# A change to a kernel

A Trainium2 kernel in Tile. Each change is traced through the code before it is run; then its result is given, and at the end why.

## The inputs

From the reference program:

~~~python
D_MODEL = 1024
BATCH = 1
SEQ = 512
DEPTH = 2
MLA_HEADS = 8
MLA_NOPE_DIM = 128
MLA_ROPE_DIM = 64
MLA_V_DIM = 128
MLA_Q_RANK = 384
MLA_KV_RANK = 256
ROPE_THETA = 10000.0
SWA_Q_HEADS = 16
SWA_KV_HEADS = 4
SWA_HEAD_DIM = 64
WINDOW = 128
REL_BUCKETS = 32
REL_MAX_DIST = 128
D_FF = 4 * D_MODEL
BLOCK = 128
LN_EPS = 1e-5
RMS_EPS = 1e-6
kernel_name = 'yoco_mla_swa_sink_t5_deepnorm'
_drawn_inputs = setup_inputs
def setup_inputs(seed: int = 0) -> dict:
    key = jax.random.key(seed)
    ks = jax.random.split(key, 20)
    n_a = DEPTH // 2
    n_b = DEPTH - n_a
    beta = (8 * DEPTH) ** -0.25
    f32 = jnp.float32
    def nrm(k, shape, fan_in, gain=1.0):
        return jax.random.normal(k, shape, f32) * (gain * fan_in ** -0.5)
    in_w = MLA_Q_RANK + MLA_KV_RANK + MLA_ROPE_DIM
    kv_k = nrm(ks[8], (D_MODEL, 1, SWA_KV_HEADS * SWA_HEAD_DIM), D_MODEL)
    kv_v = nrm(ks[9], (D_MODEL, 1, SWA_KV_HEADS * SWA_HEAD_DIM), D_MODEL, beta)
    return {
        'x': jax.random.normal(ks[0], (BATCH, SEQ, D_MODEL), f32),
        'mla_w_in': nrm(ks[1], (n_a, D_MODEL, in_w), D_MODEL),
        'mla_g_q': 1.0 + 0.05 * jax.random.normal(ks[2], (n_a, MLA_Q_RANK), f32),
        'mla_g_kv': 1.0 + 0.05 * jax.random.normal(ks[3], (n_a, MLA_KV_RANK), f32),
        'mla_w_uq': nrm(ks[4], (n_a, MLA_Q_RANK, MLA_HEADS, MLA_NOPE_DIM + MLA_ROPE_DIM), MLA_Q_RANK),
        'mla_w_uk': nrm(ks[5], (n_a, MLA_KV_RANK, MLA_HEADS, MLA_NOPE_DIM), MLA_KV_RANK),
        'mla_w_uv': nrm(ks[6], (n_a, MLA_KV_RANK, MLA_HEADS, MLA_V_DIM), MLA_KV_RANK, beta),
        'mla_w_o': nrm(ks[7], (n_a, MLA_HEADS * MLA_V_DIM, D_MODEL), MLA_HEADS * MLA_V_DIM, beta),
        'kv_w_shared': jnp.concatenate([kv_k, kv_v], axis=1).reshape(D_MODEL, 2 * SWA_KV_HEADS * SWA_HEAD_DIM),
        'swa_w_q': nrm(ks[10], (n_b, D_MODEL, SWA_Q_HEADS * SWA_HEAD_DIM), D_MODEL),
        'swa_sinks': 0.5 * jax.random.normal(ks[11], (n_b, SWA_Q_HEADS), f32),
        'swa_w_o': nrm(ks[12], (n_b, SWA_Q_HEADS * SWA_HEAD_DIM, D_MODEL), SWA_Q_HEADS * SWA_HEAD_DIM, beta),
        'rel_bias': 0.5 * jax.random.normal(ks[13], (REL_BUCKETS, SWA_Q_HEADS), f32),
        'mlp_w_up': nrm(ks[14], (DEPTH, D_MODEL, D_FF), D_MODEL),
        'mlp_w_down': nrm(ks[15], (DEPTH, D_FF, D_MODEL), D_FF, beta),
        'ln_mix_g': 1.0 + 0.05 * jax.random.normal(ks[16], (DEPTH, D_MODEL), f32),
        'ln_mix_b': 0.02 * jax.random.normal(ks[17], (DEPTH, D_MODEL), f32),
        'ln_mlp_g': 1.0 + 0.05 * jax.random.normal(ks[18], (DEPTH, D_MODEL), f32),
        'ln_mlp_b': 0.02 * jax.random.normal(ks[19], (DEPTH, D_MODEL), f32),
    }
def setup_inputs(seed=0):
    import zlib
    import numpy as np
    out = dict(_drawn_inputs(seed))
    spreads = {}
    factors = {'mla_g_q': 8.0, 'mla_g_kv': 8.0, 'mla_w_uk': 2.722, 'swa_sinks': 22.926, 'rel_bias': 4.223}
    for name, (base, spread) in spreads.items():
        noise = np.random.default_rng([zlib.crc32(name.encode()), seed]).standard_normal(out[name].shape)
        drawn = base * np.exp(spread * noise) if base else spread * noise
        out[name] = __import__('jax').numpy.asarray(drawn.astype(out[name].dtype))
    for name, factor in factors.items():
        out[name] = (out[name] * factor).astype(out[name].dtype)
    return out
~~~

## The kernel

This version passes the check below. Parts that the changes do not touch are left out, as marked.

~~~python
import math
from contextlib import ExitStack
import numpy as np
import concourse.bass as bass
from concourse import mybir
F32 = mybir.dt.float32
F32R = mybir.dt.float32r
AF = mybir.ActivationFunctionType
ALU = mybir.AluOpType
PSUM = bass.MemoryType.PSUM
DRAM = bass.MemoryType.DRAM
P = 128
D = 1024
S = 512
NT = S // P
KD = D // P
QR, KVR = 384, 256
H = 8
NOPE, ROPE = 128, 64
FF = 4096
NFF = 4
SQH, SKVH, SHD = 16, 4, 64
GRP = SQH // SKVH
ALPHA = math.sqrt(2.0)
MLA_SCALE = (NOPE + ROPE) ** -0.5
SWA_SCALE = SHD ** -0.5
NEG = -3.0e38
LN_EPS, RMS_EPS = 1e-5, 1e-6
BANDW = 384
POOL_O, POOL_SO = (0, 2), (0, 1, 2, 6, 7)
WARM = 9
ON_POOL = ("w_h", "w_o", "w_sq", "w_so")
# ... lines 33 to 39 stand in the diff
    with ExitStack() as top:
        cp = top.enter_context(tc.tile_pool(name="cp", bufs=1))
        wp = top.enter_context(tc.tile_pool(name="wp", bufs=1))
        xp = top.enter_context(tc.tile_pool(name="xp", bufs=1))
        sp = top.enter_context(tc.tile_pool(name="sp", bufs=1))
        xtok = top.enter_context(tc.tile_pool(name="xtok", bufs=1))
        ps = top.enter_context(tc.tile_pool(name="ps", bufs=1, space=PSUM))
        dr = top.enter_context(tc.tile_pool(name="dr", bufs=1, space=DRAM))
        in_order = [False]
        class Ordered:
            def __init__(self, engine):
                self.engine = engine
            def __getattr__(self, name):
                f = getattr(self.engine, name)
                if not in_order[0]:
                    return f
                return lambda *args, **kw: tc.keep_in_program_order(f(*args, **kw))
        class Engines:
            vector, scalar, gpsimd = Ordered(core.vector), Ordered(core.scalar), Ordered(core.gpsimd)
            def __getattr__(self, name):
                return getattr(core, name)
        nc = Engines()
        n_names = [0]
        lo, hi = slice(0, 64), slice(64, 128)
        def nm(s):
            n_names[0] += 1
            return f"{s}_{n_names[0]}"
        def bank(cols=512, tag="mm", bufs=6):
            return ps.tile([P, cols], F32, tag=tag, bufs=bufs, name=nm(tag), padded_shape=[P, 512])
        def tbank():
            return bank(512, "tr", 2)
        def f32(ap):
            return ap.bitcast(F32)
        def split(dst_h, dst_l, src, engine=None, keep=False):
            high = nc.scalar.activation(dst_h, src, AF.Copy)
            if keep:
                pe(high)
            with behind(state.pop("open", None)):
                low = (engine or nc.vector).tensor_sub(dst_l, src, f32(dst_h))
            if pinned[0] and engine is None:
                pe(low)
            return high, low
# ... lines 82 to 85 left out
        def behind(pair):
            both = ExitStack()
            for ins in pair or ():
# ... lines 89 to 93 left out
        def group(dst, pairs, first=True, last=True, **kw):
            for i, (st, mv) in enumerate(pairs):
# ... lines 96 to 110 left out
        def queue(name, ap, low=nc.vector, after=None):
            index = len(stream)
            def make(pieces=1, between=None):
                cols = ap.shape[-1]
                raw = at_hand.pop(index) if index in at_hand else raw_tile()
                wh, wl = tiles_of_weights()
                for j in range(pieces):
# ... lines 118 to 123 left out
                    with behind((state[after],) if after else None):
                        state["plain"] = split(wh[:, c], wl[:, c], raw[:, c], low)
                return wh, wl
            def fetch(raw):
# ... lines 128 to 130 left out
            fetchers[index] = fetch
            stream.append((name, make))
            off_ring.append(False)
        def aside_of(i):
# ... lines 135 to 138 left out
            pair = mp.tile([P, 2, 1024], F32R, tag=tag, bufs=bufs, name=nm("w_" + tag))
            return pair[:, 0], pair[:, 1]
        mlp_pool = [None]
        def queue_seven(name, key, chunk):
# ... lines 143 to 155 left out
            def grown(a, jp, *more, aside=None):
                wh, wl = tiles_of_weights(aside)
                after = None
                if aside and not early:
                    after = state.pop("plain", None)
                elif (key, a, jp, bool(more)) == ("U", "b", 0, True):
                    after = state.get("s4")
                elif (key, a, more) == ("U", "a", (1, 0)):
                    after = state.pop(("s2", jp), None)
# ... lines 165 to 168 left out
                if more:
# ... lines 170 to 173 left out
                    if aside:
                        later.append(add_more)
# ... lines 176 to 193 left out
            def alone(jp, aside=None):
# ... lines 195 to 197 left out
                with behind(state["plain"] if aside else state.pop("f1", None) if key == "D" else None):
# ... lines 199 to 209 left out
            def add(n, asides=(None, None)):
                for jp, aside in enumerate(asides):
                    make = (lambda jp=jp, aside=aside: of[n](jp, aside)) if aside else (lambda jp=jp: of[n](jp))
                    stream.append((name, make))
                    off_ring.append(aside is not None)
# ... lines 215 to 230 left out
        for h in range(1, H):
            if h == 4:
                queue("w_uv", io["w_uv"][1])
            queue("w_h", io["w_h"][h], nc.gpsimd, {1: "cq", 2: "q", 3: "qr"}.get(h))
# ... lines 235 to 242 left out
        def mlp_stream(l):
            holds.append(len(stream) + 2)
# ... lines 245 to 250 left out
            preloads.append(add["U", 0].preload)
            for i, (which, q, n) in enumerate(steps_of()):
# ... lines 253 to 258 left out
            ends.append(len(stream))
# ... lines 260 to 282 left out
        def weights(name):
# ... lines 284 to 291 left out
            got, wh, wl = ready.pop(i)
# ... lines 293 to 298 left out
        class Feat:
# ... lines 300 to 305 left out
            def turn(self, t):
# ... lines 307 to 316 left out
        def load_x(k, n):
            at = k // 4, slice(k % 4, k % 4 + n)
            src, high, low = xraw[at[0]][:, at[1], :], x0.hs[at[0]][:, at[1], :], x0.ls[at[0]][:, at[1], :]
            if k > 1:
                fetch_x(k, n, nc.sync)
            if k == 0:
                pe(nc.vector.tensor_copy(high, src))
                state["open"] = (nc.vector.tensor_sub(low, src, f32(high)),)
                pe(*state["open"])
                return
            with behind(state["plain"] if k == 1 else None):
                split(high, low, src)
# ... lines 329 to 374 left out
        def load_gb(which, l):
            if which == "mix":
# ... lines 377 to 408 left out
        def layer_norm(t, gb, dst=None, last=False):
# ... lines 410 to 414 left out
            while t == 0 and later:
                with behind((state["rs"],)):
                    later.pop(0)()
# ... lines 418 to 441 left out
        class TokMajor:
# ... lines 443 to 451 left out
            def part(self, t, kp):
                while len(self.w) <= kp:
                    self.w.append(weights(self.name))
                if t not in self.b:
                    self.b[t] = bank()
                self.group(self.b[t], t, kp, self.w[kp])
                self.done.add((t, kp))
                if kp == 3:
                    self.evac(t, slice(0, 512), self.b[t])
            def finish(self, gb=None, dst=None, early=None, gb_at=None):
                for kp in range(4):
                    for t in range(NT):
                        if (t, kp) not in self.done:
                            self.part(t, kp)
                    if kp == gb_at:
                        gb = gb()
                if gb is not None:
                    ws = [weights(self.name) for _ in range(4)]
                    if callable(gb):
                        gb = gb()
                    for t in range(NT):
                        b = bank()
                        for kp in range(4):
                            self.group(b, t, kp, ws[kp])
                        pinned[0] = True
                        with tc.high_priority():
                            self.evac(t, slice(512, D), b)
                        with tc.high_priority():
                            layer_norm(t, gb, dst)
                        prepare(early[t])
                        pinned[0] = False
                        if t in (1, 2):
                            with tc.high_priority():
                                dst.turn(t - 1)
                else:
                    bs = [bank() for _ in range(NT)]
                    for kp in range(4):
                        w = weights(self.name)
                        for t in range(NT):
                            self.group(bs[t], t, kp, w)
                    for t in range(NT):
                        self.evac(t, slice(512, D), bs[t])
        def run_steps(units, ahead, scores, turn, mix, fill, per, lag, rest, todo=()):
            total = sum(f[0] for f in fill)
            n, spent, at = len(units), 0.0, 0
            for u in range(-ahead, n):
                if u + ahead < n:
                    scores(*units[u + ahead])
                target = total * (u + ahead + 1) / (n + ahead)
                while at < len(fill) and (spent < target or fill[at][1] <= u) and fill[at][2] <= u:
                    fill[at][3]()
                    spent += fill[at][0]
                    at += 1
# ... lines 505 to 511 stand in the diff
            for f in fill[at:]:
                f[3]()
            for f in rest:
                f()
            for u in range(n, n + lag):
                if (u - lag) % per == per - 1:
                    mix(units[u - lag][0])
        stats = [None] * NT
        def count(t, c):
            n = 256 if t == NT - 1 else 512
            if stats[t] is None:
                stats[t] = sp.tile([P, D // n, 6], F32, tag="bn", bufs=4, name=nm("bn"), padded_shape=[P, 4, 6])
            for i in range(c.start // n, c.stop // n):
                pin(nc.vector.bn_stats(stats[t][:, i, :], xs[t][:, i * n : (i + 1) * n]))
                if i == 0:
                    m2 = stats[t][:, 0, 2:3]
                    pin(nc.vector.tensor_scalar(m2, m2, LN_EPS * D, None, ALU.add))
        def add_scaled(t, c, b):
            pin(nc.vector.scalar_tensor_tensor(xs[t][:, c], xs[t][:, c], ALPHA, b, ALU.mult, ALU.add))
        def add_plain(t, c, b):
            nc.vector.tensor_add(xs[t][:, c], b, xs[t][:, c])
        def add_scaled_last(t, c, b):
            add_scaled(t, c, b)
            count(t, c)
        def add_last(t, c, b):
            add_plain(t, c, b)
            count(t, c)
        def feat_major(src, w, dst, cols=slice(0, S), ks=range(KD)):
            wh, wl = w
            for k in ks:
                kc = slice(k * P, (k + 1) * P)
                group(dst, three(wh[:, kc], wl[:, kc], src.h(k, cols), src.l(k, cols)), k == 0, k == KD - 1)
        def begin(src, names, evacs, between):
            state["hold"] = first_v + 1
            ws = [weights(name) for name in names]
            def products(half_):
                late = []
                for w, evac in zip(ws, evacs):
                    cols = slice(half_ * 256, half_ * 256 + 256)
                    b = bank(256)
                    feat_major(src, w, b, cols)
                    late.append((evac, cols, b))
                return late
            late = products(0)
            for i, f in enumerate(between):
                with tc.high_priority():
                    src.turn(NT - 2 + i)
# ... lines 559 to 584 left out
        class XFactors(Factors):
# ... lines 586 to 595 left out
            def turn(self, t):
                half_, tk = t // 2, slice(t % 2 * P, (t % 2 + 1) * P)
                if t == NT - 1:
                    self.b = self.scratch()
                    with tc.issue_after(self.low[1].ins):
# ... lines 601 to 604 left out
                for n in range(2):
                    pt = tbank().rearrange("p (a b) -> p a b", a=4)
                    pts.append(pt)
# ... lines 608 to 610 left out
                    if half_ == 0:
                        high = self.part(n + 1, 0)[:, :, tk]
                        nc.scalar.activation(high, pt, AF.Copy)
                    nc.scalar.activation(f32(self.xf[half_][:, n, :, tk]), pt, AF.Copy)
                    if half_ == 0:
                        nc.vector.tensor_sub(self.part(n + 1, 1)[:, :, tk], pt, f32(high))
                if half_ == 1:
# ... lines 618 to 622 left out
                    self.low = split(self.part(5, 0)[:, :, tk], self.part(5, 1)[:, :, tk], self.a[:, :, tk], keep=True)
                if t == NT - 1:
                    for i in (1, 0):
                        tk = slice(i * P, (i + 1) * P)
                        if i == 0:
                            with tc.issue_after(self.low[1].ins):
# ... lines 629 to 631 left out
            def rest(self):
# ... lines 633 to 639 left out
        def mlp(src, gb, dst, mp, layer):
            u2 = [mp.tile([P, 512], F32, name=nm("u2")) for _ in range(2)]
# ... lines 642 to 645 left out
            class Block:
# ... lines 647 to 660 left out
                def up(self, n):
                    w = [weights("up")]
                    if (self.q, n) == (0, 5):
                        src.rest()
                    w.append(weights("up"))
                    for j in range(4):
                        self.up_part(n, j, w[j // 2])
                        if j % 2:
                            self.up_out(n, j // 2)
                            if j == 3:
                                self.up_end(n)
                        if (self.q, n) == (0, 1) and j in (0, 3):
                            with tc.high_priority():
                                src.turn(NT - 2 + j // 3)
                def up_part(self, n, j, w):
                    b = self.bank(("U", {3: 3}.get(n) or own_bank[n]), j // 2)
# ... lines 677 to 684 left out
                def up_end(self, n):
                    done = {6: "a11", 7: "a21", 4: "a22"}.get(n)
                    if done:
                        with behind(state.get("first") if self.q == 0 and n in (7, 4) else None):
                            nc.scalar.activation(self.g[done], self.g[done], AF.Relu)
                            nc.scalar.activation(self.g[done], self.g[done], AF.Square)
                def up_out(self, n, i):
                    pairs = slice(2 * i, 2 * i + 2)
                    of = lambda key: self.banks[("U", key), i].rearrange("p (a b) -> p a b", a=2)
                    first = state.get("first") if self.q == 0 and n in (7, 4) else None
# ... lines 695 to 698 left out
                    elif n == 2:
                        with behind(state.pop("s4", None) if i == 1 else None):
# ... lines 701 to 714 left out
                def factor(self, n):
                    f = mp.tile([P, 2, 4, 256], F32R, tag="fac", bufs=3, name=nm("fac"))
                    g = [self.g.get(a) for a in ("a11", "a12", "a21", "a22")]
                    pair = split(f[:, 0], f[:, 1], self.down.sum(n, *g))
                    if (self.q, n) == (0, 1):
                        state["f1"] = state["first"] = pair
                    self.fac[n] = f
                def down_(self, n):
                    w = [weights("down") for _ in range(2)]
                    f = self.fac.pop(n)
                    key = {3: 5}.get(n) or own_bank[n]
# ... lines 726 to 738 left out
                def down_out(self, n, t, b):
                    add = add_scaled if self.q == 0 else add_plain
                    if n == 1 and self.q == 0:
                        nc.vector.tensor_copy(u2[t], b)
                    elif n in (1, 6):
                        nc.vector.tensor_add(u2[t], b, u2[t])
# ... lines 745 to 754 left out
            class LastBlock(Block):
# ... lines 756 to 761 left out
                def fetch(self, n):
# ... lines 763 to 770 left out
                        for m in (1, 5, 6) if n == 1 else (n,):
                            self.raw[m] = [quad[:, 2 * jp : 2 * jp + 2] for jp in range(2)]
                    for jp in range(2):
                        pe(nc.sync.dma_start(self.raw[n][jp], of[jp]))
                def grow(self, n, r, c):
                    for jp in range(2):
                        nc.gpsimd.dma_start(self.raw[n][jp], self.chunk(r, c, jp), accum_op=ALU.add)
                def high(self, n, jp):
                    if n in (5, 3):
                        pair = tiles_of_weights()
                    else:
                        both = xp.tile([P, 2, 1024], F32R, tag="xt", bufs=8, name=nm("wx"))
                        pair = both[:, 0], both[:, 1]
                    self.w[n][jp] = pair
                    nc.scalar.activation(pair[0], self.raw[n][jp].rearrange("p a b -> p (a b)"), AF.Copy)
                def low(self, n, jp, engine):
                    wh, wl = self.w[n][jp]
                    engine.tensor_sub(wl, self.raw[n][jp].rearrange("p a b -> p (a b)"), f32(wh))
                def sum_up(self, n):
                    self.vs = getattr(self, "vs", {})
                    self.vs[n] = self.down.sum(n, *[self.g.get(a) for a in ("a11", "a12", "a21", "a22")])
                def factor_high(self, n):
                    if n in (1, 2, 4, 6):
                        self.sum_up(n)
                    self.fac[n] = f = mp.tile([P, 2, 4, 256], F32R, tag="fac", bufs=3, name=nm("fac"))
                    nc.scalar.activation(f[:, 0], self.vs[n], AF.Copy)
                def factor_low(self, n):
                    f = self.fac[n]
                    nc.vector.tensor_sub(f[:, 1], self.vs[n], f32(f[:, 0]))
                def into_bank(self, key, t, src):
                    nc.scalar.activation(self.bank(("D", key), t), src, AF.Copy)
                def copy_out(self, key, t, to):
                    nc.scalar.activation(to, self.bank(("D", key), t), AF.Copy)
                def times(self, n, t, key):
                    self.product(self.bank(("D", key), t), self.fac[n], t, self.w[n], False)
                def tops(self, t):
                    nc.vector.tensor_add(xs[t][:, lows], self.bank(("D", 2), t), u2[t])
                    count(t, lows)
# ... lines 809 to 815 stand in the diff
                    self.mv[t] = mv = sp.tile([P, 2], F32, tag="mv", bufs=4, name=nm("mv"))
                    nc.vector.bn_aggr(mv, stats[t])
                    stats[t] = None
                    self.r[t] = rsqrt_of(mv[:, 1:2])
                def centre(self, t):
                    x = xs[t]
                    nc.vector.scalar_tensor_tensor(x, x, self.mv[t][:, 0:1], self.gb[0], ALU.subtract, ALU.mult)
                def scale(self, t):
                    nc.scalar.activation(xs[t], xs[t], AF.Copy, scale=self.r[t])
                def shift(self, t):
                    nc.gpsimd.tensor_add(xs[t], xs[t], self.gb[1])
                    if dst is None:
                        pe(nc.sync.dma_start(out[t * P : (t + 1) * P, :], xs[t]))
                def low_right(self, t):
                    take(2 + t, highs, self.bank(("D", 1), t))
                    count(2 + t, highs)
                def low_left(self, t, i=0, n=1):
                    c = slice(i * 512 // n, (i + 1) * 512 // n)
                    b = self.ends[t, i]
                    self.product(b, self.fac[4], t, self.w[4], False, c)
                    nc.vector.tensor_add(xs[2 + t][:, c], b, u2[t][:, c])
                    count(2 + t, c)
                def fill_end(self, t, i=0, n=1):
                    c = slice(i * 512 // n, (i + 1) * 512 // n)
                    self.ends[t, i] = b = bank(512 // n)
                    nc.scalar.activation(b, xs[2 + t][:, c], AF.Copy)
                def run(self, gb):
                    plan = []
                    def at(time, f, *args):
                        plan.append((time, len(plan), lambda: f(*args)))
                    def up_half(n, i):
                        w = weights("up")
                        for j in (2 * i, 2 * i + 1):
                            self.up_part(n, j, w)
                    def vectors():
                        self.gb = gb()
                    pool, vector = nc.gpsimd, nc.vector
                    state["hold"] = state["next"]
                    end = dst is None
                    for i, (n, start) in enumerate(((6, -17.3), (7, -11.5), (4, -5.8))):
                        for half_ in range(2):
                            at(start + 2.9 * half_, up_half, n, half_)
                            at(start + 2.9 * half_ + 3.1, self.up_out, n, half_)
# ... lines 859 to 877 stand in the diff
                    at(-5.9, self.low, 2, 0, pool)
                    at(-5.0, self.low, 2, 1, pool)
                    at(-5.9, self.fetch, 4)
                    at(-4.8, self.up_end, 7)
                    at(-4.0, self.factor_low, 2)
# ... lines 883 to 894 stand in the diff
                    at(3.2, self.sum_up, 5)
                    at(4.5, self.factor_high, 5)
                    at(5.4, self.times, 2, 0, 2)
                    at(5.5, self.factor_low, 5)
                    at(5.5, self.copy_out, 1, 0, u2[0])
                    at(6.2, self.copy_out, 1, 1, u2[1])
                    at(6.3, self.grow, 6, 1, 1)
                    at(6.7, self.sum_up, 3)
                    for jp in range(2):
                        at(6.8 + jp, self.high, 3, jp)
                    at(8.2, self.times, 2, 1, 2)
                    for t in range(2):
                        at(8.9, self.into_bank, 5, t, xs[t][:, highs])
                    at(9.1, self.tops, 0)
                    at(10.1, self.factor_high, 3)
                    at(10.2, self.low, 3, 0, vector)
                    at(10.3, self.low, 3, 1, vector)
                    at(10.4, self.fetch, 7)
                    at(10.9, self.times, 5, 0, 5)
                    for jp in range(2):
                        at(11.2 + jp, self.high, 4, jp)
                    at(12.9, self.factor_low, 3)
                    at(13.3, self.factor_high, 6)
# ... lines 918 to 934 stand in the diff
                    at(19.7, self.copy_out, 5, 0, xs[0][:, highs])
                    at(19.8, self.factor_low, 7)
                    at(20.4, self.fill_end, 0)
                    at(20.9, self.low, 4, 0, vector)
                    at(20.9, self.low, 4, 1, vector)
                    at(21.8, self.times, 6, 0, 1)
                    at(22.0, self.copy_out, 5, 1, xs[1][:, highs])
                    for i in range(1 + end):
                        at(22.1, self.fill_end, 1, i, 1 + end)
                    at(22.6, self.factor_high, 4)
# ... lines 945 to 953 stand in the diff
                    at(30.2, self.copy_out, 1, 0, u2[0])
                    at(31.0, self.low_right, 0)
                    at(31.1, self.scale, 1)
                    at(32.1, self.shift, 1)
                    at(32.2, self.low_left, 0)
                    at(34.4, self.moments, 2)
                    at(34.5, self.centre, 2)
                    at(34.6, self.times, 7, 1, 1)
                    at(36.0, self.copy_out, 1, 1, u2[1])
                    at(36.0, self.scale, 2)
                    at(36.1, self.low_right, 1)
                    at(37.1, self.shift, 2)
                    if end:
                        parts = []
                        at(36.2, lambda: parts.extend(last_tokens(self.gb)))
                        for i in range(2):
                            at(38.0 + i, self.low_left, 1, i, 2)
                        at(40.0, lambda: last_norm(self.gb, *parts))
                    else:
# ... lines 973 to 979 stand in the diff
                        at(39.0, self.moments, 3)
                        at(39.1, self.centre, 3)
                        at(39.2, self.scale, 3)
                        at(39.3, self.shift, 3)
                        at(39.4, next_weights, 1)
                    for _, _, f in sorted(plan, key=lambda x: x[:2]):
                        f()
            blocks = [(LastBlock if q == NFF - 1 else Block)(q) for q in range(NFF)]
            last = blocks[NFF - 1]
            steps = list(steps_of())
            at = {}
            for i, (which, q, n) in enumerate(steps):
                if which == "D":
                    i_q = steps.index(("U", q, {1: 6, 2: 2}.get(n, 4)))
                    end = ("U", q + 1, {2: 2, 3: 2}.get(n, 6))
                    i_last = steps.index(end) - 1 if end in steps else len(steps) - 1
                    at.setdefault(i_q if (q, n) == (0, 1) else max(min(i - 2, i_last), i_q), []).append((q, n))
            for i, (which, q, n) in enumerate(steps):
                if which == "U":
                    blocks[q].up(n)
                else:
                    blocks[q].down_(n)
                for q_, n_ in sorted(at.get(i, ()), key=lambda x: [y[2] for y in steps if y[0] == "D" and y[1] == x[0]].index(x[1])):
                    blocks[q_].factor(n_)
            in_order[0] = True
            last.run(gb)
            in_order[0] = False
        sums = {(l, n, jp): dr.tile([P, 1040], F32, name=nm("sums")) for l in range(2) for n in (7, 4) for jp in range(2)}
        def sum_of(l, n, jp):
            return sums[l, n, jp][:, 0:1024].rearrange("p (a b) -> p a b", a=2)
        def sum_quarters(i, l, jp):
            chunk = down(l, NFF - 1)
            if i == 0:
                pe(nc.sync.dma_start(sum_of(l, 7, jp), chunk(1, 1, jp)))
            elif i == 1:
                nc.gpsimd.dma_start(sum_of(l, 7, jp), chunk(0, 1, jp), accum_op=ALU.add)
            elif i == 2:
                pe(nc.sync.dma_start(sum_of(l, 4, jp), sum_of(l, 7, jp)))
            else:
                r = (0, 1)[i - 3]
                nc.gpsimd.dma_start(sum_of(l, 4, jp), chunk(r, 0, jp), accum_op=ALU.add)
        ed = dr.tile([SQH, BANDW], F32, name="ed")
        band = dr.tile([SQH, P, 256], F32, name="band")
        with tc.tile_pool(name="mla", bufs=1) as mp:
# ... lines 1024 to 1036 left out
            cq.append(mp.tile([P, 2, S], F32R, name="cq2"))
# ... lines 1038 to 1057 left out
            def normed_t(nrm, fs, g, dst):
                for f in fs:
# ... lines 1060 to 1062 left out
                    high, low = dst[f] if isinstance(dst[f], tuple) else (dst[f][:, 0, :], dst[f][:, 1, :])
                    state["cq"] = nc.scalar.activation(high, pt, AF.Copy, scale=g[:, f : f + 1])
                    nc.vector.scalar_tensor_tensor(low, pt, g[:, f : f + 1], f32(high), ALU.mult, ALU.subtract)
# ... lines 1066 to 1109 left out
            for t in range(NT):
                with tc.high_priority():
                    kvn.append(normed(kvb[t], KVR))
# ... lines 1113 to 1122 left out
            for t in range(NT):
# ... lines 1124 to 1141 left out
                with tc.high_priority():
                    qn.append(normed(qb[t], QR))
            v_h, v_l = [], []
            def values_in():
                v_h.append(xp.tile([P, NT, S], F32R, tag="xt", bufs=8, name=nm("vh")))
                v_l.append(xp.tile([P, NT, S], F32R, tag="xt", bufs=8, name=nm("vl")))
# ... lines 1148 to 1174 left out
            def pair_rotary(hp):
# ... lines 1176 to 1179 left out
                for j, own in enumerate((lo, hi)):
                    state["qr"] = nc.scalar.activation(qr[j][own, :], pt[own, :], AF.Copy)
                for j, (own, other) in enumerate(((lo, hi), (hi, lo))):
# ... lines 1183 to 1212 left out
            def scores(h, i):
# ... lines 1214 to 1252 left out
            def turn(h, i):
# ... lines 1254 to 1270 left out
                split(
                    pth[:, : i + 1, c], ptl[:, : i + 1, c], pt[:, : (i + 1) * P].rearrange("p (a b) -> p a b", b=P)
                )
            def mix(h):
                vh, vl = v_h[h // 4], v_l[h // 4]
                vc = slice((h % 4) * P, (h % 4 + 1) * P)
                pth, ptl = heads[h]["pt"]
                b = bank()
                for kb in range(NT):
                    c = slice(kb * P, S)
                    group(
                        b[:, c], three(vh[:, kb, vc], vl[:, kb, vc], pth[:, kb, c], ptl[:, kb, c]),
                        kb == 0, kb == NT - 1,
                    )
                split(oh[h // 4][:, h % 4, :], ol[h // 4][:, h % 4, :], b)
            proj = TokMajor(Pair(oh, ol), add_scaled_last, "w_o")
            w1 = []
            def values_first():
                w1.append(weights("w_uv"))
                values_in()
            fill = []
            for h in range(2, H):
                if h == 4:
                    fill.append((0, 99, -9, values_first))
                    for t in range(NT):
                        fill.append((1.3, 17, -9, lambda t=t: values(w1[0], t)))
                fill.append((1.3, 4 * h - AHEAD_S - 1, -9, lambda h=h: head_keys(h)))
                if h % 2 == 0:
                    fill.append((0.9, 4 * h - AHEAD_S - 1, -9, lambda h=h: pair_rotary(h // 2)))
                fill.append((2.0, 4 * h - AHEAD_S - 1, -9, lambda h=h: head_queries(h)))
            fill.append((0, 99, -9, fetch_next))
            fill.append((0, 99, -9, load_x_tokens))
            for t in range(2):
                for kp in range(3):
                    fill.append((1.3, 99, max(8 * kp + 10, 29 * t), lambda t=t, kp=kp: proj.part(t, kp)))
                    if t == kp == 0:
                        fill.append((0, 99, 17, preloads[0]))
            head_keys(1)
            pair_rotary(0)
            state["hold"] = hold
            head_queries(1)
            todo = [lambda i=i, l=l, jp=jp: sum_quarters(i, l, jp) for i in range(5) for l in range(2) for jp in range(2)]
            run_steps([(h, i) for h in range(H) for i in range(NT)], AHEAD_S, scores, turn, mix, fill, NT, 2,
                      [lambda kp=kp: proj.part(2, kp) for kp in range(2)], todo)
        gp = top.enter_context(tc.tile_pool(name="gp", bufs=1))
        def fetch_two(i, room):
            for j in range(2):
                fetchers[i + j](room[:, j, :])
        fetch_two(first_o + 6, gp.tile([P, 2, 1024], F32, tag="gb", bufs=1, name=nm("raw2")))
        gb = lambda: load_gb("mix", 0)
        x2 = Feat()
        with tc.tile_pool(name="mlp0", bufs=1) as mp:
            mlp_pool[0] = mp
            state["hold"] = holds[0]
            x1 = XFactors(mp)
            proj.finish(gb, x1, (0, 2, 0, 2), 1)
            mlp(x1, lambda: load_gb("mlp", 0), x2, mp, 0)
        mlp_pool[0] = None
        with tc.tile_pool(name="swa", bufs=1) as mp:
            khh = [mp.tile([P, S], F32R, name=nm("skh")) for _ in range(SKVH)]
            kll = [mp.tile([P, S], F32R, name=nm("skl")) for _ in range(SKVH)]
            def keys(m, cols, b):
                sides = [(2 * m + a, own, to) for a, own in enumerate((lo, hi)) for to in (lo, hi)]
                for j, own, to in sides:
                    nc.scalar.activation(khh[j][to, cols], b[own, :], AF.Copy)
                for j, own, to in sides:
                    nc.vector.tensor_sub(kll[j][to, cols], b[own, :], f32(khh[j][own, cols]))
            vv, dv = [mp.tile([P, NT - 1, SKVH, P], F32R, name=nm("vv")) for _ in range(2)]
            wv = []
            vb = {}
            room = [z[:, i, :] for z in [mp.tile([P, 2, 256], F32, tag="o", bufs=2, name=nm("vf")) for _ in range(2)] for i in range(2)]
            def values(t, half_):
                if len(wv) <= half_:
                    wv.append(weights("w_v"))
                if half_ == 0:
                    vb[t] = bank(256)
                tk = slice(t * P, (t + 1) * P)
                for k in range(4 * half_, 4 * half_ + 4):
                    wh, wl = wv[half_]
                    c = slice(k % 4 * 256, (k % 4 + 1) * 256)
                    group(vb[t], three(x2.h(k, tk), x2.l(k, tk), wh[:, c], wl[:, c]), k == 0, k == 7)
            def values_out(t):
                heads_of = lambda z: z.rearrange("p (j d) -> p j d", j=4)
# ... lines 1354 to 1388 left out
            def query_parts(m, cols, b):
                if qs[2 * m] is None:
                    qs[2 * m : 2 * m + 2] = [mp.tile([P, S], F32R, tag="q", bufs=4, name=nm("q")) for _ in range(2)]
                for a, (own, other) in enumerate(((lo, hi), (hi, lo))):
# ... lines 1393 to 1397 left out
            def scores(h, _):
# ... lines 1399 to 1404 left out
                for n2 in range(2):
                    b = bank().rearrange("p (a b) -> p a b", a=2)
                    bs.append(b)
# ... lines 1408 to 1444 left out
            def turn(h, _):
# ... lines 1446 to 1462 left out
            def mix(h):
# ... lines 1464 to 1466 left out
                def both(st, high, low):
                    return [(st[:, j, :], high), (st[:, j, :], low)]
                for n2 in range(2):
# ... lines 1470 to 1485 left out
                    low = mp.tile([64, 2, 2, P], F32, tag="low", bufs=1, name=nm("low"))
                    with behind((sinks[min(h + 4, SQH - 1)],) if n2 else None):
                        nc.scalar.activation(low, parts[hi], AF.Copy)
                    for a, to in enumerate((lo, hi)):
                        with behind((recips[min(h + 4, SQH - 1)],) if n2 else None):
                            nc.vector.tensor_add(
                                o[to, n2, :].rearrange("p (n q) -> p n q", n=2),
                                parts[lo, :, a, :], low[:, :, a, :],
# ... lines 1494 to 1498 left out
            fill = []
            for m in range(2, 8):
                for part in range(2):
                    fill.append((2.6, 2 * m - AHEAD_B - 3 + part, -9, lambda m=m, part=part: queries(m, part)))
                if m == 2:
                    for t in range(2, NT):
                        fill.append((2.6, 0, -9, lambda t=t: more_values(t)))
# ... lines 1506 to 1512 left out
            fill.append((0, 11, 11, hold_back))
            for t, kp, u in ((0, 0, 11), (0, 1, 12), (1, 0, 14), (1, 1, 14), (2, 0, 14), (2, 1, 14), (0, 2, 15), (1, 2, 16), (2, 2, 16)):
                if (t, kp) == (0, 1):
                    fill.append((0, 12, 12, fetch_fourth))
                if (t, kp) == (0, 2):
                    fill.append((0, 15, 15, go_on))
                if (t, kp) == (1, 0):
                    fill.append((0, 13, 13, lambda: fetch_two(
                        first_so + 6, xp.tile([P, 2, 1024], F32, tag="xt", bufs=8, name=nm("raw2"))
                    )))
                fill.append((1.3 if t < 2 else 0, u, u, lambda t=t, kp=kp: proj.part(t, kp)))
            fill.append((0, 16, 16, preloads[1]))
# ... lines 1525 to 1531 left out
            run_steps([(h, 0) for h in range(SQH)], AHEAD_B, scores, turn, mix, fill, 2, 2, [])
        gb = lambda: load_gb("mix", 1)
        with tc.tile_pool(name="mlp1", bufs=1) as mp:
# ... lines 1535 to 1634 left out
~~~

## The check

Each version is built for the chip and then run in the instruction-level simulator with its race detector on. The run must end, and the outputs must be finite and agree with the reference within bounds. A version can fail by a data race, a semaphore race, a deadlock, NaN or inf, wrong values, a read of memory that it has not written, or a refusal by the build. The simulator fills memory that was never written with NaN and refuses most reads of bytes that still belong to an earlier tile. Tile gives a tile its slot at its first write; tiles of one tag take their slots in the order in which the code first writes them, while other ready work may be reordered; a deadlock over slots is found when the kernel is built.

## Change 1, to the kernel above

~~~diff
--- before.py
+++ after.py
@@ -33,7 +33,6 @@
 STEPS = "U'1 D5 U'2 D3 U'5 D6 D7 U'3 D4 U'6 U'7 U'4 D'1 D'2"
 FIRST_STEPS, LAST_STEPS = "U'1 U'2 U'5 U'3 U'6 U'7 U'4 D'1 D'2", "U'1 D5 U'2 D3 U'5 D6 D7 U'3 D4"
 AHEAD_S, AHEAD_B = 3, 2
-SUMS_FROM = 4
 C_MASK, C_COS, C_SIN = 0, 512, 768
 C_ALL = 1024
 def build(tc, core, io, out):
@@ -505,7 +504,7 @@
                 if u < 0:
                     continue
                 turn(*units[u])
-                if todo and u >= SUMS_FROM:
+                if todo and u % 3 == 2:
                     todo.pop(0)()
                 if u >= lag and (u - lag) % per == per - 1:
                     mix(units[u - lag][0])
@@ -809,7 +808,6 @@
                 def norm_top(self, t):
                     take(t, highs, self.bank(("D", 1), t))
                     count(t, highs)
-                    self.moments(t)
                 def moments(self, t):
                     self.mv = getattr(self, "mv", {})
                     self.r = getattr(self, "r", {})
@@ -859,19 +857,19 @@
                     for time in (-17.2, -14.3, -11.4):
                         at(time, prepare, 1)
                     at(-17.9, self.fetch, 1)
-                    at(-17.8, self.fetch, 2)
-                    at(-17.7, self.fetch, 3)
+                    at(-12.8, self.fetch, 2)
+                    at(-1.5, self.fetch, 3)
                     at(-16.1, self.high, 1, 0)
                     at(-15.1, self.high, 1, 1)
                     at(-15.0, self.low, 1, 0, pool)
                     at(-14.0, self.low, 1, 1, pool)
                     at(-13.0, self.factor_high, 2)
                     at(-12.9, self.grow, 5, 0, 1)
-                    at(-10.4, self.high, 2, 0)
+                    at(-6.4, self.high, 2, 0)
                     at(-9.2, self.up_end, 6)
                     at(-7.1, self.factor_high, 1)
                     at(-6.0, self.high, 2, 1)
-                    at(-6.0, self.factor_low, 1)
+                    at(-5.4, self.factor_low, 1)
                     for t in range(2):
                         at(-8.0, pool.tensor_sub, xs[t][:, lows], xs[t][:, lows], u2[t])
                         at(-1.0, pool.tensor_sub, xs[2 + t][:, highs], xs[2 + t][:, highs], xs[t][:, highs])
@@ -883,12 +881,12 @@
                     for t in range(2):
                         at(-2.7, self.into_bank, 1, t, u2[t])
                     at(0.1, vectors)
-                    at(-1.4, self.high, 5, 0)
-                    at(-0.3, self.low, 5, 0, pool)
+                    at(1.4, self.high, 5, 0)
+                    at(1.6, self.low, 5, 0, pool)
                     at(0.0, self.times, 1, 0, 1)
-                    at(0.4, self.high, 5, 1)
-                    at(0.5, self.low, 5, 1, pool)
-                    at(1.0, self.up_end, 4)
+                    at(1.5, self.high, 5, 1)
+                    at(1.7, self.low, 5, 1, pool)
+                    at(0.3, self.up_end, 4)
                     at(2.8, self.times, 1, 1, 1)
                     for t in range(2):
                         at(3.1, self.into_bank, 2, t, xs[t][:, lows])
@@ -918,17 +916,17 @@
                     at(13.6, self.times, 5, 1, 5)
                     at(14.0, self.tops, 1)
                     at(15.5, lambda: add_plain(2, highs, self.bank(("D", 5), 0)))
-                    at(14.4, self.high, 7, 0)
-                    at(15.4, self.high, 7, 1)
-                    at(15.5, self.low, 7, 0, pool)
-                    at(16.5, self.low, 7, 1, pool)
+                    at(16.7, self.high, 7, 0)
+                    at(17.7, self.high, 7, 1)
+                    at(19.1, self.low, 7, 0, pool)
+                    at(20.5, self.low, 7, 1, pool)
                     at(16.2, self.factor_low, 6)
                     at(16.3, self.times, 3, 0, 5)
-                    at(16.5, self.high, 6, 0)
+                    at(13.4, self.high, 6, 0)
                     at(17.4, self.sum_up, 7)
-                    at(17.5, self.high, 6, 1)
-                    at(17.8, self.low, 6, 0, pool)
-                    at(18.8, self.low, 6, 1, pool)
+                    at(13.5, self.high, 6, 1)
+                    at(14.7, self.low, 6, 0, pool)
+                    at(16.9, self.low, 6, 1, pool)
                     at(18.6, lambda: add_plain(3, highs, self.bank(("D", 5), 1)))
                     at(18.7, self.factor_high, 7)
                     at(19.0, self.times, 3, 1, 5)
@@ -945,9 +943,11 @@
                     at(23.7, self.factor_low, 4)
                     at(24.5, self.times, 6, 1, 1)
                     at(25.0, self.norm_top, 0)
+                    at(25.1, self.moments, 0)
                     at(26.8, self.centre, 0)
                     at(27.2, self.times, 7, 0, 1)
                     at(28.0, self.norm_top, 1)
+                    at(29.2, self.moments, 1)
                     at(28.1, self.scale, 0)
                     at(29.1, self.shift, 0)
                     at(29.7, self.centre, 1)
@@ -973,7 +973,7 @@
                         def next_weights(n):
                             state["hold"] = max(state["hold"], state["next"])
                             prepare(n)
-                        at(22.7, next_weights, 2)
+                        at(29.8, next_weights, 2)
                         at(33.0, dst.turn, 0)
                         at(37.0, dst.turn, 1)
                         at(38.0, self.low_left, 1)
~~~

### Trace

1. The hunks, in order:
- Constants: `SUMS_FROM = 4` is deleted.
- `run_steps`: the pop condition becomes `u % 3 == 2`. It decides which `sum_quarters` DMAs into the DRAM `sums` tiles are issued.
- `norm_top`: it loses `self.moments(t)`, which touches `stats`, `mv` and `r`.
- First plan hunk: `fetch` 2 and 3 move later (raw tiles), as do `high(2,0)` (tag "xt") and `factor_low(1)`.
- Second plan hunk: both halves of `high`/`low` 5 move later, and `up_end(4)` moves earlier.
- Third plan hunk: `high`/`low` 7 move later, `high`/`low` 6 earlier, so their "xt" tiles swap order.
- Fourth plan hunk: `moments` 0 and 1 become entries of their own.
- Last hunk: `next_weights(2)` moves from 22.7 to 29.8.

2. Does any printed line still use the deleted constant? The only printed use was `if todo and u >= SUMS_FROM:`, which is replaced. That closes.

3. How many sums are popped? The list is `for i in range(5) for l in range(2) for jp in range(2)`, so 5*2*2 = 20 entries. The MLA call passes `[(h, i) for h in range(H) for i in range(NT)]`, so n = 8*4 = 32. `for u in range(-ahead, n)` runs u from -3 to 31, and `if u < 0: continue` skips the first three.
- Before: u = 4..31 gives 28 chances, and all 20 entries are popped.
- After: `u % 3 == 2` holds for u = 2, 5, 8, 11, 14, 17, 20, 23, 26, 29. That is 10 chances with one `todo.pop(0)()` each.

4. Which ten are popped?
- u = 2, 5, 8, 11: i = 0 for (l, jp) = (0,0), (0,1), (1,0), (1,1). These write `sum_of(l, 7, jp)`.
- u = 14, 17, 20, 23: i = 1 for the same four. These accumulate into `sum_of(l, 7, jp)`.
- u = 26, 29: i = 2 for (0,0) and (0,1). These copy `sum_of(0, 7, jp)` to `sum_of(0, 4, jp)`.

Left over are i = 2 for l = 1 (2 entries) and i = 3, 4 for both layers (8 entries), ten in all.

5. Is the rest of `todo` issued elsewhere? After the loop in `run_steps` come `for f in fill[at:]`, `for f in rest` and the trailing `mix` calls; none touches `todo`. Its default is `()`, and the second call, `run_steps([(h, 0) for h in range(SQH)], ..., 2, 2, [])`, passes none. The printed lines following the MLA call are `gp`, `fetch_two`, `gb`, `x2` and the MLP; none pops it. No printed line drains the list.

6. Consequence for layer 1: `sum_of(1, 4, jp)` is written first by `pe(nc.sync.dma_start(sum_of(l, 4, jp), sum_of(l, 7, jp)))` at i = 2 and nowhere else in print. For l = 1 that instruction is never created, nor are its accumulations. The two tiles `sums[1, 4, 0]` and `sums[1, 4, 1]` therefore have no writer.

7. Who reads them? `sums` exists only for n in (7, 4), and `LastBlock` has `at(-5.9, self.fetch, 4)` and `at(10.4, self.fetch, 7)`, whose DMA is `pe(nc.sync.dma_start(self.raw[n][jp], of[jp]))`. The lines choosing `of` are left out. Block 4 has no printed `grow`, and `high(4, jp)` and `low(4, jp)` take `raw[4]` as the complete weight, so the precomputed sum is its evident source. In layer 1 `fetch(4)` then reads DRAM that no instruction wrote.

8. Consequence for layer 0: `sum_of(0, 4, jp)` holds the copy of sum 7 without `chunk(0, 0, jp)` and `chunk(1, 0, jp)`. This is a finite but wrong weight for `low_left` of product 4. It would raise no error by itself.

9. Are the separated moments safe? For t = 0, `norm_top` is at 25.0, `moments` at 25.1, `centre` at 26.8 and `scale` at 28.1. For t = 1 the times are 28.0, 29.2, 29.7 and 31.1. `mv`, `r` and the statistics exist before `centre` and `scale`. No other `count(0, ...)` or `count(1, ...)` falls between. This closes by the sorted plan.

10. Do the raw-tile moves break the shared tile of 1, 5 and 6? The order is `high(1)` -16.1/-15.1, `low(1)` -15.0/-14.0, `grow(5)` -12.9, `high(5)` 1.4/1.5, `low(5)` 1.6/1.7, `grow(6)` 6.3, `high(6)` 13.4/13.5, `low(6)` 14.7/16.9. Each accumulation follows the reads of the former contents, and Tile tracks those dependences.

Block 2 goes `fetch` -12.8, `high` -6.4/-6.0, `low` -5.9/-5.0. Block 3 goes `fetch` -1.5, `high` 6.8/7.8. Fetches 3 and 4 swap allocation order; their tag and slot count are in left-out lines.

11. Can "xt" stall? Its new order is 1, 1, 2, 2, 4, 4, 6, 6, 7, 7 over eight slots. The last two may take the tiles of `w[1]`, whose final use is `times(1, 1, 1)` at 2.8, well before 16.7. Previously block 6 took them. No cycle appears here.

12. Is `up_end(4)` too early? The second `up_out(4, 1)` lies at -5.8 + 2.9 + 3.1 = 0.2, before 0.3, and the first reader of a22 with a printed time after that is `sum_up(5)` at 3.2. `factor_low(1)` at -5.4 follows `factor_high(1)` at -7.1 and precedes `times(1, 0, 1)` at 0.0. `low(7)` ends at 20.5, before `times(7, 0, 1)` at 27.2. These hold. `next_weights(2)` still precedes `next_weights(1)` at 39.4.

13. The ranking puts the missing `todo` entries first: they are missing on every schedule. Layer 1's product-4 sums have no writer at all, which should be met as a read of unwritten DRAM, at build or in simulation. NaN on the way is the near alternative label. Layer 0's incomplete sums would give wrong values even without that. A read of never-written memory is the forecast.

Verdict before the run: it reads memory that it has not written, or goes out of bounds (chance of passing: 3 in 100).

### Result

The version produced NaN or inf.

~~~text
NonfiniteError: sums_30_176 has 131072 nan elements, 100%
~~~

## Trying a fix

Steps 3 to 7 found this fault. The 131072 NaN elements of `sums_30_176` are the 128 x 1024 elements that `sum_of` exposes, none of them written; likely a layer 1 product-4 tile. The ten chances have to issue all 20 entries, so each must issue two.

~~~diff
--- before.py
+++ after.py
@@ -506,5 +506,6 @@
                 turn(*units[u])
                 if todo and u % 3 == 2:
-                    todo.pop(0)()
+                    for _ in range(2):
+                        todo.pop(0)()
                 if u >= lag and (u - lag) % per == per - 1:
                     mix(units[u - lag][0])
~~~

Ten chances with two pops each issue exactly 20 entries, the last pair at `u` = 29, and the order of first write, accumulation and copy is unchanged. Every sum is then complete before the first MLP. Each pair holds the two `jp` halves of one sum, on separate tiles. The risk left is later DMA issue during attention, or a fault in the moved plan entries, such as the swapped fetches 3 and 4, that the NaN hid. Chance of passing: 90 in 100.

The patched version passed the check.

The patch cures the fault: all 20 entries are issued and the check passes, though the patched version was not run on a chip. It keeps the `u % 3 == 2` rhythm but gives up one DMA per chosen unit. The cause's "each must issue two" is too strong: a drain of `todo` after the loop in `run_steps` is another place. The run does not show which tile `sums_30_176` is, and it tested no moved plan entry alone.

## Why change 1 failed

The deciding rule comes from the code: an instruction that is never issued writes nothing, and Tile orders only the instructions that exist. Before the change, `u >= SUMS_FROM` gave 28 chances for the 20 entries, so the list was empty before the loop ended. A chip would be harmed too: layer 1 would take whatever the DRAM held, and layer 0's `sum_of(0, 4, jp)` would lack both accumulations.

The trace in hindsight. The forecast was right about the cause: steps 3 to 7 reach it. The report came as NaN in a `sums` tile, whereas step 13 put first "a read of never-written memory", met "at build or in simulation", and called NaN "the near alternative label". The failing version built, so the missing first write raised no refusal by the build. Step 7 inferred the source of `fetch(4)`, whose lines are left out, and the message is consistent with that. The second fault, layer 0's unfinished sums in step 8, was not reported separately; the patched version issues those accumulations at `u` = 20 and 26.

To carry over. When a change thins the condition under which a loop pops a work list, count the chances against the entries, look for a drain after the loop, and name which buffers lose their only writer or are left with only part of their updates.
